# A change to a kernel

A Trainium2 kernel in raw Bass. Each change is traced through the code before it is run; then its result is given, and at the end why.

## The inputs

From the reference program:

~~~python
D_MODEL = 1024
BATCH = 1
SEQ = 512
DEPTH = 4
N_MIXERS = 3
EPS = 1e-6
CHUNK = 128
A_WIDTH = 2 * D_MODEL
A_GROUPS = 8
A_GROUP_DIM = A_WIDTH // A_GROUPS
HEAD_DIM = 128
B_HEADS = D_MODEL // HEAD_DIM
B_PATTERNS = ((128, 1), (512, 4), (2048, 16))
N_B_GROUPS = len(B_PATTERNS)
B_WIDTH = B_HEADS * HEAD_DIM
B_IN_WIDTH = 3 * N_B_GROUPS * B_WIDTH + B_WIDTH
ROPE_DIM = HEAD_DIM // 4
ROPE_THETA = 500000.0
POOL_SIZES = (2, 4, 8, 16)
N_POOL = len(POOL_SIZES)
C_WIDTH = 2 * D_MODEL
C_GROUP = C_WIDTH // N_POOL
N_A = (DEPTH + 2) // 3
N_B = (DEPTH + 1) // 3
N_C = DEPTH // 3
DEPTH_2 = 2
GRID_W = 64
CTX_LEN = 256
N_LAYERS_A = (DEPTH_2 + 2) // N_MIXERS
N_LAYERS_B = (DEPTH_2 + 1) // N_MIXERS
N_LAYERS_C = DEPTH_2 // N_MIXERS
N_MOD = 6
HEAD_DIM_2 = 64
N_HEADS = D_MODEL // (2 * HEAD_DIM_2)
V_HEAD_DIM = 2 * HEAD_DIM_2
Q_BLOCK = 128
ROPE_THETA_2 = 10000.0
D_FF = 4 * D_MODEL
HYENA_EMB_DIM = 33
HYENA_FILTER_ORDER = 64
HYENA_SHORT_WIDTH = 3
CONV_WIDTH = 31
def setup_inputs(seed=0):
    out = dict(first_inputs(seed))
    for name, value in second_inputs(seed + 1).items():
        if name != "x":
            out[name + "_2"] = value
    return out
def setup_inputs(seed=0):
    import zlib
    import numpy as np
    out = dict(_drawn_inputs(seed))
    spreads = {}
    factors = {'b_q_gain': 7.577,
     'b_k_gain': 6.677,
     'norm_mix_pre_2': 3.272,
     'norm_mix_post_2': 4.014,
     'norm_mlp_pre_2': 3.641,
     'norm_mlp_post_2': 4.183,
     'attn_lambda_2': 8.0,
     'attn_subln_2': 7.015,
     'hy_b_in_2': 5.621,
     'hy_b_short_2': 6.767,
     'hy_filt_freq_2': 5.085,
     'hy_b_out_2': 8.0}
    for name, (base, spread) in spreads.items():
        noise = np.random.default_rng([zlib.crc32(name.encode()), seed]).standard_normal(out[name].shape)
        drawn = base * np.exp(spread * noise) if base else spread * noise
        out[name] = jnp.asarray(drawn.astype(out[name].dtype))
    for name, factor in factors.items():
        out[name] = (out[name] * factor).astype(out[name].dtype)
    return out
~~~

## The kernel

This version passes the check below. Parts that the changes do not touch are left out, as marked.

~~~python
from contextlib import ExitStack
import numpy as np
import concourse.bass as bass
from concourse import mybir
F32 = mybir.dt.float32
F32R = mybir.dt.float32r
BF16 = mybir.dt.bfloat16
ALU = mybir.AluOpType
ACT = mybir.ActivationFunctionType
AX = mybir.AxisListType
P = 128
S = 512
D = 1024
KD = D // P
TT = S // P
# ... lines 16 to 42 left out
def flat_rows(ap):
    shape = ap.shape
# ... lines 45 to 49 left out
class Signal:
# ... lines 51 to 53 left out
    def did(self, *event):
        self.n += self.step
        self.at[event] = self.n
        return self.sem, self.step
    def also(self, *event):
        self.at[event] = self.n
    def of(self, *event):
        return self.sem, (self.counted[event] if self.counted is not None else 1)
# ... lines 62 to 64 left out
    def then_inc(self, *a):
        return self
    def wait_ge(self, *a):
        return self
    def sem_inc(self, *a):
        return self
    def matmul(self, *a, **k):
        return self
# ... lines 73 to 83 left out
def panels_of(I):
# ... lines 85 to 98 left out
    def mlp(L, l):
        for iq in range(4):
            for n in range(4):
                add(I["w_mlp_in_2"][l], 0, iq * D + n * 256, L, "i", iq, n)
            for n in range(4):
                add(I["w_mlp_out_2"][l], iq * KD, n * 256, L, "o", iq, n)
# ... lines 105 to 131 left out
    mlp("M0", 0)
# ... lines 133 to 137 left out
    mlp("M1", 1)
    return src, at
def setting(nc, ctx, I):
    E = Env()
    def sb(name, shape, dt=F32, st=ctx):
        return st.enter_context(nc.sbuf_tensor(name, shape, dt))
# ... lines 144 to 146 left out
    E.x = sb("x", [P, KD, S])
    E.Yh, E.Yl = phase(("Yh", [P, KD, S], F32R), ("Yl", [P, KD, S], F32R))
    E.xctx, E.kcF = phase(("xctx", [P, KD, CTX], F32), ("kcF", [P, 2, 2, 512], F32))
    _, E.wt1H, E.pwH = phase(("overYh", [P, KD, S], F32), ("wt1H", [P, TT, 512], F32), ("pwH", [P, 4, S], F32))
    sb("overY", [P, 2 * KD, S])
    E.Wr = sb("Wr", [P, 2, 2048])
    E.Wh, E.Wl = sb("Wh", [P, 2, 2048], F32R), sb("Wl", [P, 2, 2048], F32R)
    E.ones, E.ident = sb("ones", [P, P]), sb("ident", [P, P])
    E.PK = sb("PK", [P, NCOL])
    E.mod = sb("mod", [P, 112])
    E.GC = sb("GC", [P, 2, 5, KD])
    E.sc2 = sb("sc2", [P, KD, 2])
    E.eps = sb("eps", [P, 2])
    E.acc = sb("acc", [P, S])
    E.rc = sb("rc", [P, 2, TT])
# ... lines 162 to 168 stand in the diff
    E.kspec = nc.dram_tensor("kspec", (2, TT, P, D), F32).ap()
    sb("line", [P, 16])
    with ExitStack() as over:
        E.Ah, E.Al = sb("Ah", [P, KD, S], F32R, over), sb("Al", [P, KD, S], F32R, over)
        E.stage, E.rows = phase(("stage", [P, TT, D], F32), ("rows", [P, 4, P], F32))
        E.vA, E.wsT, E.bA, E.szA, E.modw, E.macc, E.ssA, E.vst = phase(
            ("vA", [P, TT, AW], F32), ("wsT", [P, 8, P], F32), ("bA", [P, 8, P], F32), ("szA", [P, 2, S], F32),
            ("modw", [P, 2, 2, 512], F32), ("macc", [P, 512], F32), ("ssA", [P, 16], F32), ("vst", [P, 2, S], F32))
        E.QB, E.KB, E.VB, E.maskB, E.PB, E.ropeB, E.onB, E.stB = phase(
            ("QB", [P, 3, 2, S], F32), ("KB", [P, 3, 2, S], F32), ("VB", [P, 3, TT, 256], F32),
            ("maskB", [P, 27 * P], BF16), ("PB", [P, 2304], F32), ("ropeB", [32, 2, S], F32), ("onB", [P, 2, P], F32),
            ("stB", [P, TT, 4], F32))
        E.xcC, E.s0C, E.s1C, E.Ch, E.Cl, E.szC, E.cntC = phase(
            ("xcC", [P, 2, S + 16], F32), ("s0C", [P, S + 16], F32), ("s1C", [P, S + 16], F32),
            ("Ch", [P, 4, S], F32R), ("Cl", [P, 4, S], F32R), ("szC", [P, 4, S], F32), ("cntC", [P, 4, S], F32))
        E.QD, E.KD, E.VD, E.Uh, E.Ul, E.PD, E.ropeD, E.stD = phase(
            ("QD", [P, 4, S], F32), ("KDt", [P, 4, S + CTX], F32), ("VD", [P, TT + CT, 512], F32),
            ("Uh", [P, KD, CTX], F32R), ("Ul", [P, KD, CTX], F32R), ("PD", [P, 2, S + CTX], F32),
            ("ropeD", [P, 2, S], F32), ("stD", [P, 24], F32))
        E.yt, = phase(("yt", [P, KD, S], F32))
        E.x0H, E.wH, _, E.uH = phase(("x0H", [P, KD, S], F32), ("wH", [P, KD, S], F32), ("over1", [P, 2, TT, 512], F32),
                                     ("uH", [P, 2, S + 2], F32))
        _, E.hdF, E.kF, E.hsF, E.hdiffF = phase(
            ("over2", [P, 4, S], F32), ("hdF", [64, 2, S], F32), ("kF", [64, S], F32),
            ("hsF", [P, TT, 512], F32), ("hdiffF", [P, TT, 512], F32))
    E.tabF, E.woF, E.dlF, E.zF, E.w2F, E.w1F, E.colF = phase(
        ("tabF", [P, 2, TT, 256], F32), ("woF", [64, 2 * D], F32), ("dlF", [P, D], F32), ("zF", [33, S], F32),
        ("w2F", [64, 2, 64], F32), ("w1F", [33, 64], F32), ("colF", [P, 16], F32))
    E.kS, E.yS, _, E.tabH, E.tabI, E.wt0H, E.soH = phase(
        ("kS", [P, 2, TT, 512], F32), ("yS", [P, 2, TT, 512], F32), ("over0", [P, 2 * KD, S], F32),
        ("tabH", [P, 2, TT, 256], F32), ("tabI", [P, 2, 2, 512], F32), ("wt0H", [P, TT, 512], F32),
        ("soH", [P, 512], F32))
    E.kS0 = E.Yh[:].bitcast(F32).rearrange("p (w f) n -> p w f n", w=2)
    E.p1D = E.rs[:].rearrange("p a n -> p (a n)")[:, 0:NK]
    E.wsr = E.vst[:].rearrange("p a n -> p (a n)").rearrange("p (g n) -> p g n", g=8)
    E.cst = E.QD[:].rearrange("p (t a) n -> p t (a n)", t=CT)
    E.lamD = E.PD[:, 0, 0:256].rearrange("p (a n) -> p a n", a=4)
    E.panels, E.at = panels_of(I)
    E.I = I
# ... lines 208 to 210 left out
def shift(E, l, c, k, ctx=False):
    o = (96 if ctx else 48 * l) + 8 * c
    return E.mod[:, o + k:o + k + 1]
def signals(E, sems, counted):
    E.signals = {n: Signal(s, step, counted and counted[n]) for n, (s, step) in sems.items()}
    E.T, E.X, E.HI, E.LO, E.A, E.V, E.G = (E.signals[n] for n in ("tile", "aux", "hi", "lo", "act", "dve", "pool"))
    E.RAW = [E.signals["raw0"], E.signals["raw1"]]
    E.MODW = [E.signals["modw0"], E.signals["modw1"]]
    E.STK = [E.signals["stk0"], E.signals["stk1"]]
# ... lines 220 to 222 left out
def sp_program(E, sp):
# ... lines 224 to 226 left out
    for p, src in enumerate(E.panels):
# ... lines 228 to 230 left out
        sp.dma_start(E.Wr[:, s, :].rearrange("p (k n) -> p k n", k=src.shape[1]), src).then_inc(*E.RAW[s].did(p))
def pool_program(E, pool):
    A, V, G, HI, LO, X = E.A, E.V, E.G, E.HI, E.LO, E.X
# ... lines 234 to 242 left out
    def norm(L, hi, lo, cols=S):
        for k in range(1, KD, 2):
            pool.wait_ge(*A.of("nh", L, k))
            pool.tensor_tensor(lo[:, k, :], tmp[:, k % 4, 0:cols], hi[:, k, :].bitcast(F32), ALU.subtract).then_inc(*G.did("h", L, k))
# ... lines 247 to 249 left out
    def mixer_a(L):
        norm(L, E.Ah, E.Al)
# ... lines 252 to 311 left out
    def mlp(L, zero):
        norm(L, E.Ah, E.Al)
        for iq in range(4):
            for n in range(4):
                begin(L, "i", iq, n)
            out(L, iq)
        post(L, zero)
# ... lines 319 to 334 left out
                pool.tensor_tensor(t, tmp[:, 3, :], ks, ALU.mult).then_inc(*G.did("H", "mr", half, fi))
                pool.tensor_tensor(mi, tmp[:, 2, :], ks, ALU.mult).then_inc(*G.did())
                pool.tensor_tensor(u, tmp[:, 3, :], kc, ALU.mult).then_inc(*G.did("H", "mi", half, fi))
# ... lines 338 to 340 left out
                pool.tensor_tensor(mi, mi, u, ALU.add).then_inc(*G.did("H", "mirror", half, fi))
# ... lines 342 to 352 left out
    norm("U", E.Uh, E.Ul, CTX)
# ... lines 354 to 356 left out
    mlp("M0", False)
    G.also("end", "M0")
    hyena()
    mlp("M1", False)
def pe_program(E, pe):
    T, X, A, V, G, LO = E.T, E.X, E.A, E.V, E.G, E.LO
    x, tmp, tmpf, sq, rc, ones, ident, psx, psf = E.x, E.tmp, E.tmpf, E.sq, E.rc, E.ones, E.ident, E.psx, E.psf
    Ah, Al, Yh, Yl = E.Ah, E.Al, E.Yh, E.Yl
    bank = [E.ps[b][:] for b in range(4)] + [psx[:, b, :] for b in range(4)]
    emptied = {}
    def into(b):
        if b in emptied:
            pe.wait_ge(*emptied[b])
# ... lines 370 to 374 left out
    def mm3(o, ah, al, bh, bl, first, last):
        pe.matmul(o, ah, bh, start=first, stop=False)
        pe.matmul(o, ah, bl, start=False, stop=False)
        return pe.matmul(o, al, bh, start=False, stop=last)
    def part(W, p, k, c0, c1, kt):
        return W[:, p % 2, :].rearrange("p (k n) -> p k n", k=kt)[:, k, c0:c1]
    def tile_f(p, n, hi, lo, b, event, emptied_by, ready=None, kt=KD, cols=S):
        into(b)
        for k in range(kt):
            if ready:
                pe.wait_ge(*ready(k))
            m = mm3(bank[b][:, 0:cols], part(E.Wh, p, k, n * P, n * P + P, kt), part(E.Wl, p, k, n * P, n * P + P, kt),
                    hi[:, k, :], lo[:, k, :], k == 0, k == kt - 1)
        m.then_inc(*T.did(*event))
        emptied[b] = emptied_by
    def tile_t(p, pair, hi, lo, b, event, emptied_by, ready=None):
        into(b)
        for j, t in enumerate(pair):
            for k in range(KD):
                if ready:
                    pe.wait_ge(*ready(k))
                m = mm3(bank[b][:, j * 256:(j + 1) * 256], hi[:, k, t * P:(t + 1) * P], lo[:, k, t * P:(t + 1) * P],
                        part(E.Wh, p, k, 0, 256, KD), part(E.Wl, p, k, 0, 256, KD), k == 0, k == KD - 1)
        m.then_inc(*T.did(*event))
        emptied[b] = emptied_by
# ... lines 400 to 403 left out
    def rms_sum(src, o, event, cols=S):
        for t in range(cols // P):
            m = pe.matmul(o[:, t:t + 1], src[:, t * P:(t + 1) * P], ones[:, 0:1], start=True, stop=True)
        m.then_inc(*X.did(*event))
    def rms_spread(o, event):
        for t in range(TT):
            m = pe.matmul(o[:, t * P:(t + 1) * P], rc[:, 0, t:t + 1].to_broadcast([P, P]), ident[:], start=True, stop=True)
        m.then_inc(*X.did(*event))
    def norm_sums(L, before):
        into(6)
        pe.wait_ge(*V.of("acc", before))
        rms_sum(E.acc, psx[:, 2, :], ("rsum", L))
        emptied[6] = A.of("rsq", L)
        into(7)
        pe.wait_ge(*V.of("rinv", L))
        rms_spread(psx[:, 3, :], ("spread", L))
        emptied[7] = V.of("nt", L, 7)
    def square_sum(k, event, cols=S):
        pe.matmul(psx[:, 2, 0:cols], ones[:], sq[:, k % 2, 0:cols], start=(k == 0), stop=(k == KD - 1)).then_inc(*X.did(*event))
    def out(L, half):
        for n in range(4):
# ... lines 425 to 429 left out
    def preamble():
        pe.wait_ge(*E.signals["ld_x"].of(TT - 1))
        pe.wait_ge(*E.signals["ld_ident"].of())
        pe.wait_ge(*V.of("ones"))
        for k in range(KD):
            b = k % 4
            into(b)
            for t in range(TT):
                m = pe.transpose(bank[b][:, t * P:(t + 1) * P], E.stage[:, t, k * P:(k + 1) * P], ident[:])
            m.then_inc(*X.did("x_t", k))
            emptied[b] = V.of("x", k)
            if k:
                pe.wait_ge(*A.of("xsq", k - 1))
                square_sum(k - 1, ("xss", k - 1))
        pe.wait_ge(*A.of("xsq", KD - 1))
        square_sum(KD - 1, ("summed", "A0"))
        emptied[6] = A.of("rsq", "A0")
        pe.wait_ge(*E.signals["ld_rows"].of(sum(len(p) for p in PACKS) - 1))
        off = 0
        for n, p in enumerate(PACKS):
            r = sum(c for _, c in p)
            m = pe.transpose(psx[:, 0, off:off + r], E.rows[0:r, n, :], ident[0:r, 0:r])
            off += r
        m.then_inc(*X.did("PK"))
        emptied[4] = V.of("PK")
    def mixer_a(L, j, before):
        if before:
            norm_sums(L, before)
        def mod_sum(nb):
            whos = (0, 1) if j == 0 and nb < 4 else (0,)
            if nb == 0:
                into(5)
            for who in whos:
                pe.wait_ge(*V.of("mac", L, nb, who))
                t = E.szA[:, 0, :] if who else E.macc[:]
                for r in range(4):
                    c = nb * 4 + 64 * who + r
                    m = pe.matmul(psx[:, 1, c:c + 1], t[:, r * P:(r + 1) * P], ones[:, 0:1], start=True, stop=True)
                m.then_inc(*X.did("modsum", L, nb, who))
        for n in range(8):
            p = begin(L, "v", n)
            for u in range(2):
                tile_t(p, (2 * u, 2 * u + 1), Ah, Al, 2 * (n % 2) + u, (L, "v", n, u), V.of(L, "v", n, u), h_ready(L) if n + u == 0 else None)
# ... lines 473 to 476 left out
        for g in range(8):
            b = 2 + g // 4
            into(4 + b)
            m = pe.transpose(psx[:, b, (g % 4) * P:(g % 4) * P + P], E.wsr[:, g, :], ident[:])
            if g % 4 == 3:
                m.then_inc(*X.did(L, "wsT", g // 4))
                emptied[4 + b] = V.of(L, "wsT", g // 4)
        for half in range(2):
            for q in range(4 * half, 4 * half + 4):
                p = begin(L, "z", q)
                for f in range(2):
                    tile_f(p, f, Ah, Al, f, (L, "z", q, f), A.of(L, "z", q, f))
                used(p)
                for f in range(2):
                    into(4 + 2 * f)
                    pe.wait_ge(*V.of(L, "vs", q, f))
                    for t in range(TT):
                        m = pe.matmul(psx[:, 2 * f, t * P:(t + 1) * P], E.vst[:, f, t * P:(t + 1) * P], E.wsT[:, q, :], start=True, stop=True)
                    m.then_inc(*X.did(L, "mix", q, f))
                    emptied[4 + 2 * f] = V.of(L, "mixr", q, f)
                p = begin(L, "u", q)
                for f in range(2):
                    tile_f(p, f, Ah, Al, 2 + f, (L, "u", q, f), V.of(L, "yu", q, f))
# ... lines 500 to 504 left out
        emptied[5] = V.of("mod", L)
    def mixer_b():
# ... lines 507 to 509 left out
        def ssq(i, t):
            r = t % 2
            into(6 + r)
            pe.wait_ge(*A.of("B", "sq", i, t))
            pe.matmul(psx[:, 2 + r, :], ones[:], sq[:, r, :], start=True, stop=True).then_inc(*X.did("B", "ssq", i, t))
# ... lines 515 to 561 left out
        def back(i, u):
# ... lines 563 to 565 left out
            pe.transpose(bank[1][:, j * P:(j + 1) * P], onB[:, u % 2, :], ident[:]).then_inc(*X.did("B", "back", i, u))
            if j == TT - 1:
                emptied[1] = V.of("B", "yz", i, hh)
        for i in range(4):
# ... lines 570 to 590 left out
            for f in range(2):
                tile_f(p, f, Ah, Al, (nb + f) % 4, ("B", "z", i, f), A.of("B", "z", i, f))
# ... lines 593 to 609 left out
    def mixer_c():
        norm_sums("C", "B")
        for g in range(4):
            for part_, by in (("x", "xc"), ("z", "z")):
                for n in range(2):
                    p = begin("C", part_, g, n)
                    for f in range(2):
                        c = 2 * n + f
                        tile_f(p, f, Ah, Al, c, ("C", part_, g, c), A.of("C", by, g, c), h_ready("C") if g + c == 0 and part_ == "x" else None)
# ... lines 619 to 627 left out
    def filters():
        pe.wait_ge(*E.signals["ld_f"].of(11))
        for j in range(3):
            lhs, rhs = (E.w1F[:], E.zF[:]) if j == 0 else (E.w2F[:, j - 1, :], E.hdF[:, (j - 1) % 2, :])
            into(4)
            if j:
                pe.wait_ge(*A.of("F", "hd", j - 1))
            pe.matmul(psx[0:64, 0, :], lhs, rhs, start=True, stop=True).then_inc(*X.did("F", "l", j))
            emptied[4] = V.of("F", "a", j)
            for k in range(3 * j, min(3 * j + 3, KD)):
# ... lines 638 to 640 left out
                into(b)
                for t in range(CT):
                    m = pe.transpose(bank[b][:, t * P:(t + 1) * P], E.cst[:, t, k * P:(k + 1) * P], ident[:])
                m.then_inc(*X.did("F", "ct", k))
                emptied[b] = V.of("F", "cx", k)
                if k == 0:
                    into(6)
                pe.wait_ge(*A.of("F", "csq", k))
                square_sum(k, ("F", "css", k) if k < KD - 1 else ("summed", "U"), CTX)
        emptied[6] = A.of("rsq", "U")
        pe.wait_ge(*A.of("F", "hd", 2))
        hd = E.hdF[:, 0, :].rearrange("p (i e) -> p e i", e=2)
        for half in range(2):
            c0 = half * 512
            for t in range(TT):
                into(4)
                into(5)
                at = hd[:, t // 2, t % 2 * P:(t % 2 + 1) * P]
                pe.matmul(psx[:, 0, :], at, E.woF[:, c0:c0 + 512], start=True, stop=True)
                pe.matmul(psx[:, 1, :], at, E.woF[:, D + c0:D + c0 + 512], start=True,
                          stop=True).then_inc(*X.did("F", "w", half, t))
                emptied[4], emptied[5] = V.of("F", "m1", half, t), V.of("F", "m2", half, t)
            pe.wait_ge(*V.of("F", "hs", half, TT - 1))
            for fi in range(2):
                for w, src in ((0, E.hsF), (1, E.hdiffF)):
                    for e in range(2):
                        into(2 * w + e)
                        for k in (2 * e, 2 * e + 1):
                            m = pe.matmul(bank[2 * w + e], E.tabF[:, w, k, fi * P:(fi + 1) * P], src[:, k, :], start=(k == 2 * e), stop=(k == 2 * e + 1))
                        emptied[2 * w + e] = V.of("F", "kc", half, fi, w)
                    m.then_inc(*X.did("F", "k", half, fi, w))
    def post(L, last):
        into(7)
        pe.wait_ge(*V.of("acc", L))
        rms_sum(E.acc, psx[:, 3, :], ("rsum2", L))
        pe.wait_ge(*V.of("rinv2", L))
        rms_spread(psx[:, 3, :], ("spread2", L))
# ... lines 678 to 688 stand in the diff
        def scores(i, u):
            h, j = D_UNITS[u]
            for p in range(2):
                into(4 + 2 * p)
                into(5 + 2 * p)
# ... lines 694 to 697 left out
                emptied[4 + 2 * p] = emptied[5 + 2 * p] = A.of("D", "exp", i, u, p)
        def flip(i, u):
            into(0)
            pe.wait_ge(*V.of("D", "cmb", i, u))
            for t in range(4):
                m = pe.transpose(bank[0][:, t * P:(t + 1) * P], PD[:, u % 2, t * P:(t + 1) * P], ident[:])
            m.then_inc(*X.did("D", "f0", i, u))
            emptied[0] = A.of("D", "e0", i, u)
            into(1)
            for t in range(2):
                m = pe.transpose(bank[1][:, t * P:(t + 1) * P], PD[:, u % 2, (4 + t) * P:(5 + t) * P], ident[:])
            m.then_inc(*X.did("D", "f1", i, u))
            emptied[1] = V.of("D", "e1", i, u)
        def values(i, u):
            h, j = D_UNITS[u]
            c, b = 2 * (u % 2), 2 + h % 2
            if j == 0:
                into(b)
            for t in range(6):
# ... lines 717 to 720 left out
                m = pe.matmul(bank[b][:, j * P:(j + 1) * P], VD[:, t, h * P:(h + 1) * P], tmpf[:, c * S + t * P:c * S + (t + 1) * P],
                              start=(t == 0), stop=(t == 5))
            m.then_inc(*X.did("D", "pv", i, u))
        def sums(i, h):
            pe.wait_ge(*A.of("D", "hc", i, h))
            rms_sum(sq[:, 0, :], bank[2 + h % 2], ("D", "rs", i, h))
        def spread(i, h):
            pe.wait_ge(*V.of("D", "ri", i, h))
            rms_spread(bank[2 + h % 2], ("D", "sp", i, h))
            emptied[2 + h % 2] = V.of("D", "yn", i, h)
        for i in range(2):
            for n in range(2):
                p = begin("D", "q", i, n)
                for f in range(2):
                    c = 2 * n + f
                    tile_f(p, f, Ah, Al, c, ("D", "q", i, c), A.of("D", "q", i, c), h_ready("D") if i + c == 0 else None)
                used(p)
            for n in range(2):
                p = begin("D", "k", i, n)
                for f in range(2):
                    c = 2 * n + f
                    tile_f(p, f, Ah, Al, 2 * f, ("D", "kl", i, c), A.of("D", "kl", i, c))
                    tile_f(p, f, E.Uh, E.Ul, 2 * f + 1, ("D", "kc", i, c), V.of("D", "kc", i, c), h_ready("U") if i + c == 0 else None, cols=CTX)
                used(p)
            for n in range(2):
                p = begin("D", "v", i, n)
                for u, (pair, hi, lo) in enumerate((((0, 1), E.Uh, E.Ul), ((0, 1), Ah, Al), ((2, 3), Ah, Al))):
                    tile_t(p, pair, hi, lo, u, ("D", "v", i, n, u), V.of("D", "v", i, n, u))
# ... lines 749 to 751 left out
            for n in range(len(D_UNITS) + 3):
# ... lines 753 to 760 left out
                if n >= 6 and (n - 3) % 4 == 3:
                    spread(i, (n - 3) // 4)
            X.also("D", "end", i)
        T.also("h_end", "D")
        out("D", 0)
        post("D", False)
    def mlp(L, last):
        for iq in range(4):
            for n in range(4):
                p = begin(L, "i", iq, n)
                for f in range(2):
                    c = 2 * n + f
                    tile_f(p, f, Ah, Al, c % 4, (L, "i", iq, c), A.of(L, "relu", iq, c), h_ready(L) if iq + c == 0 else None)
                used(p)
            if iq == 3:
                T.also("h_end", L)
            out(L, iq)
        post(L, last)
    def hyena():
        nb = 0
        for m in range(4):
            for part_ in range(3):
                p = begin("H", "i", m, part_)
                for f in range(2):
                    tile_f(p, f, Ah, Al, (nb + f) % 4, ("H", "i", m, part_, f), A.of("H", "u", m, part_, f), h_ready("H") if nb + f == 0 else None)
                used(p)
                nb += 2
        T.also("h_end", "H")
        wt, spectrum = (E.wt0H, E.wt1H), (E.yS, E.kS)
        def turned(half):
            for k in range(TT):
                into(k)
                pe.wait_ge(*V.of("H", "w", 4 * half + k))
                w = E.wH[:, 4 * half + k, :].rearrange("p (i e) -> p e i", e=2)
                for t in range(TT):
                    m = pe.transpose(bank[k][:, t * P:(t + 1) * P], w[:, t // 2, t % 2 * P:(t % 2 + 1) * P], ident[:])
                m.then_inc(*X.did("H", "t", half, k))
                emptied[k] = V.of("H", "wt", half, k)
        def forward(half, fi, b0):
            for w in range(2):
                for e in range(2):
                    b = b0 + 2 * w + e
                    into(b)
                    for k in (2 * e, 2 * e + 1):
                        m = pe.matmul(bank[b], E.tabH[:, w, k, fi * P:(fi + 1) * P], wt[half][:, k, :], start=(k == 2 * e), stop=(k == 2 * e + 1))
                    emptied[b] = V.of("H", "pre", half, fi)
            m.then_inc(*X.did("H", "f", half, fi))
        def back(half, n, b):
            into(b)
            for e in range(2):
                for w in range(2):
                    for fi in range(2):
                        m = pe.matmul(bank[b][:, e * 256:(e + 1) * 256], spectrum[half][:, e, 2 * w + fi, n * P:(n + 1) * P],
                                      E.tabI[:, w, fi, e * 256:(e + 1) * 256], start=(w + fi == 0), stop=(w + fi == 2))
            m.then_inc(*X.did("H", "b", half, n))
            emptied[b] = V.of("H", "br", half, n)
# ... lines 817 to 833 left out
    def output():
        for t in range(TT):
            for q in range(2):
                b = (2 * t + q) % 4
                into(b)
                if t == 0:
                    pe.wait_ge(*V.of("px", "M1", 4 * q + 2))
                    pe.wait_ge(*G.of("px", "M1", 4 * q + 3))
                for k in range(4):
                    m = pe.transpose(bank[b][:, k * P:(k + 1) * P], x[:, 4 * q + k, t * P:(t + 1) * P], ident[:])
                m.then_inc(*X.did("O", t, q))
                emptied[b] = V.of("O", t, q)
# ... lines 846 to 861 left out
    mlp("M0", False)
    end("M0")
    hyena()
    mlp("M1", True)
    output()
def act_program(E, act):
    T, X, A, V, G, HI, RAW, MODW, STK = E.T, E.X, E.A, E.V, E.G, E.HI, E.RAW, E.MODW, E.STK
    x, tmp, tmpf, sq, rc, rs, psx, psf, ps, eps, acc = E.x, E.tmp, E.tmpf, E.sq, E.rc, E.rs, E.psx, E.psf, E.ps, E.eps, E.acc
# ... lines 870 to 880 left out
            split(p + 1)
    def gate(before):
        act.wait_ge(*T.of("end", before))
        act.wait_ge(*X.of("end", before))
        act.wait_ge(*V.of("end", before))
# ... lines 886 to 898 stand in the diff
            t = tmp[:, k % 4, 0:cols]
            act.wait_ge(*V.of("nt", L, k))
            if bias:
                act.activation(hi[:, k, :], t, ACT.Identity, bias=bias(k)).then_inc(*A.did("nh0", L, k))
                act.activation(t, t, ACT.Identity, bias=bias(k)).then_inc(*A.did("nh", L, k))
            else:
                act.activation(hi[:, k, :], t, ACT.Copy).then_inc(*A.did("nh", L, k))
    def out(L, half, squares, src, before):
        for n in range(4):
            begin(L, "o", half, n)
            if squares:
                for f in range(2):
# ... lines 911 to 914 left out
                    act.activation(sq[:, c % 2, :], src[:, c, :], ACT.Square).then_inc(*A.did(L, "osq", c))
    def preamble():
# ... lines 917 to 925 left out
        act.wait_ge(*V.of("eps"))
        for k in range(KD):
# ... lines 928 to 930 left out
            act.activation(sq[:, k % 2, :], x[:, k, :], ACT.Square).then_inc(*A.did("xsq", k))
# ... lines 932 to 934 left out
    def mixer_a(L, j, before, y_before):
# ... lines 936 to 943 left out
        norm(L, E.Ah, before, summed=None if before else L)
# ... lines 945 to 949 left out
        for n in range(8):
# ... lines 951 to 954 left out
            for u in range(2):
# ... lines 956 to 959 left out
                for jj in range(2):
# ... lines 961 to 963 left out
                    act.activation(sq[:, jj, 0:256], ps[b][:, jj * 256:(jj + 1) * 256], ACT.Square,
                                   accum_out=ssA[:, 4 + 4 * q + t:5 + 4 * q + t]).then_inc(*A.did(L, "vq", n, t))
        act.wait_ge(*V.of("ss", L, 7))
        act.activation(ssA[:, 12:16], ssA[:, 0:4], ACT.Sqrt, bias=eps[:, 0:1], scale=1.0 / AW).then_inc(*A.did(L, "vrms"))
# ... lines 968 to 991 left out
    def mixer_b():
# ... lines 993 to 996 left out
        scale = 1.0 / float(np.sqrt(P))
# ... lines 998 to 1002 left out
        def sqrt(i, t):
# ... lines 1004 to 1007 left out
            act.activation(rs[:, r, :], psx[:, 2 + r, :], ACT.Sqrt, bias=eps[:, 0:1], scale=1.0 / P).then_inc(*A.did("B", "sqrt", i, t))
# ... lines 1009 to 1014 left out
        for i in range(4):
            t = 0
            for g in range(3):
                for qk in range(2):
                    begin("B", "qk", i, g, qk)
                    for f in range(2):
# ... lines 1021 to 1028 left out
                        act.activation(sq[:, t % 2, :], ps[b][:], ACT.Square).then_inc(*A.did("B", "sq", i, t))
# ... lines 1030 to 1041 left out
            for f in range(2):
                act.wait_ge(*T.of("B", "z", i, f))
                act.wait_ge(*X.of("B", "ssq", i, 10 + f))
                act.activation(sq[:, f, :], ps[2 + f][:], ACT.Silu).then_inc(*A.did("B", "z", i, f))
# ... lines 1046 to 1118 left out
    def filters():
# ... lines 1120 to 1127 left out
        for j in range(3):
            act.wait_ge(*V.of("F", "arg", j))
            act.activation(E.hdF[:, j % 2, :], tmp[0:64, 0, :], ACT.Sin).then_inc(*A.did("F", "hd", j))
            for k in range(3 * j, min(3 * j + 3, KD)):
# ... lines 1132 to 1134 left out
                act.activation(sq[:, k % 2, 0:CTX], E.xctx[:, k, :], ACT.Square).then_inc(*A.did("F", "csq", k))
# ... lines 1136 to 1138 left out
        for half in range(2):
            c0 = half * 512
            for t in range(TT):
                if half + t:
                    act.wait_ge(*V.of("F", "m2", *((half, t - 1) if t else (half - 1, TT - 1))))
                act.activation(tmp[:, 0, :], E.dlF[:, c0:c0 + 512], ACT.Exp, scale=colF[:, 4 + t:5 + t]).then_inc(*A.did("F", "dec", half, t))
            for fi in range(2):
                for w in range(2):
# ... lines 1147 to 1149 left out
                    act.activation(sq[:, w, :], ps[2 * w + 1][:], ACT.Copy).then_inc(*A.did("F", "odd", half, fi, w))
# ... lines 1151 to 1154 left out
    def post(L, last):
        inverse(psx[:, 3, :], D, ("rsum2", L), ("rsq2", L))
        A.also("post_in", L)
        if last:
            return
        for k in range(KD):
            act.wait_ge(*(G if k % 2 else V).of("px", L, k))
            if k >= 2:
                act.wait_ge(*X.of("pss", L, k - 2))
            act.activation(sq[:, k % 2, :], x[:, k, :], ACT.Square).then_inc(*A.did("psq", L, k))
    def attention():
        QD, KDt, PD, stD, p1D = E.QD, E.KD, E.PD, E.stD, E.p1D
        gate("F")
        norm("D", E.Ah, "A3", lambda k: shift(E, 0, 0, k), None)
        act.wait_ge(*V.of("lam", 1))
        act.activation(stD[:, 18:20], stD[:, 16:18], ACT.Exp).then_inc(*A.did("lam"))
        def exp(i, u, p):
# ... lines 1172 to 1183 left out
            act.activation(p1D if p else PD[:, u % 2, :], psf[:, c:c + NK], ACT.Exp, bias=stD[:, o + 2 + p:o + 3 + p], scale=0.125,
                           accum_out=stD[:, o + 4 + p:o + 5 + p]).then_inc(*A.did("D", "exp", i, u, p))
        for i in range(2):
# ... lines 1187 to 1203 left out
            for n in range(len(D_UNITS) + 3):
# ... lines 1205 to 1212 left out
                if 1 <= n <= len(D_UNITS) and (n - 1) % 4 == 3:
# ... lines 1214 to 1218 left out
                    act.activation(sq[:, 0, :], ps[b][:], ACT.Square).then_inc(*A.did("D", "hs", i, h))
                    act.activation(acc[:], ps[b][:], ACT.Copy).then_inc(*A.did("D", "hc", i, h))
                if n >= 5 and (n - 2) % 4 == 3:
                    h = (n - 2) // 4
                    inverse(ps[2 + h % 2][:], P, ("D", "rs", i, h), ("D", "rq", i, h))
                if n >= 6 and (n - 3) % 4 == 3:
                    h = (n - 3) // 4
                    act.wait_ge(*V.of("D", "yn", i, h))
                    if i + h == 0:
                        act.wait_ge(*T.of("A3", "o", 1, 7))
                        act.wait_ge(*STK[0].of(1, 1))
                        act.wait_ge(*STK[1].of(1, 1))
# ... lines 1231 to 1238 stand in the diff
                for c in (2 * n, 2 * n + 1):
                    b = c % 4
                    act.wait_ge(*T.of(L, "i", iq, c))
                    if c >= 4:
                        act.wait_ge(*V.of(L, "y", iq, c - 4))
                    elif iq:
                        act.wait_ge(*V.of(L, "y", iq - 1, c + 4))
                    elif c == 0:
                        act.wait_ge(*V.of("h", L, 6))
                        act.wait_ge(*G.of("h", L, 7))
                    act.activation(tmp[:, b, :], ps[b][:], ACT.Relu).then_inc(*A.did(L, "relu", iq, c))
                    act.wait_ge(*V.of(L, "sqr", iq, c))
                    if c == 0:
                        act.wait_ge(*T.of(*((L, "o", iq - 1, 7) if iq else ({"M0": "D", "M1": "H"}[L], "o", 0, 7))))
                    act.activation(Yh[:, c, :], tmp[:, b, :], ACT.Copy).then_inc(*A.did(L, "yh", iq, c))
            out(L, iq, iq == 3, E.yt, L)
        post(L, last)
    def hyena():
        LDH = E.signals["ld_h"]
        gate("M0")
        act.wait_ge(*STK[0].of(1, 1))
        act.wait_ge(*STK[1].of(1, 1))
        for w in range(2):
            act.dma_start(E.tabH[:, w, :, :], I["k_tabs"][w].rearrange("(k p) n -> p k n", p=P)).then_inc(*E.signals["ld_tab"].did(w))
        for w in range(2):
# ... lines 1264 to 1270 stand in the diff
                begin("H", "i", m, part)
                for f in range(2):
                    b, r = c % 4, c % 2
                    act.wait_ge(*T.of("H", "i", m, part, f))
# ... lines 1275 to 1278 left out
                    act.activation(E.uH[:, r, 1:S + 1], ps[b][:], ACT.Identity,
                                   bias=pk(E, "hy_b_in_2", part * KD + 2 * m + f)).then_inc(*A.did("H", "u", m, part, f))
# ... lines 1281 to 1284 left out
        for half in range(2):
            for fi in range(2):
                co, so = (psx[:, 1, :], psx[:, 3, :]) if half != fi else (ps[1][:], ps[3][:])
# ... lines 1288 to 1313 left out
    mixer_c()
    A.also("end", "C")
    mixer_a("A3", 1, "C", ("C", "o", 1, 7))
    A.also("end", "A3")
    filters()
# ... lines 1319 to 1329 stand in the diff
    T, X, A, V, G, MODW = E.T, E.X, E.A, E.V, E.G, E.MODW
    x, tmp, sq, rc, rs, psx, psf, ps, eps, acc, mod, GC, yt = (
        E.x, E.tmp, E.sq, E.rc, E.rs, E.psx, E.psf, E.ps, E.eps, E.acc, E.mod, E.GC, E.yt)
    Yh, Yl = E.Yh, E.Yl
    def gate(before):
# ... lines 1335 to 1340 left out
    def inverse(asked, event):
        dve.wait_ge(*A.of(*asked))
        dve.reciprocal(rc[:, 0, 0:TT], rc[:, 0, 0:TT]).then_inc(*V.did(*event))
    def norm(L, gain, hi, lo, summed=True, src=x, cols=S):
        if summed:
            r = rs[:, 0, 0:cols]
            dve.wait_ge(*A.of("rsq", L))
            dve.reciprocal(r, r).then_inc(*V.did("rinv", L))
            dve.wait_ge(*V.of("rinv", L))
        else:
            r = psx[:, 3, 0:cols]
            inverse(("rsq", L), ("rinv", L))
            dve.wait_ge(*X.of("spread", L))
        def low(k):
            dve.wait_ge(*A.of("nh", L, k))
            dve.tensor_tensor(lo[:, k, :], tmp[:, k % 4, 0:cols], hi[:, k, :].bitcast(F32), ALU.subtract).then_inc(*V.did("h", L, k))
        for k in range(KD):
            if k >= 4 and k % 2:
                dve.wait_ge(*G.of("h", L, k - 4))
            dve.scalar_tensor_tensor(tmp[:, k % 4, 0:cols], src[:, k, :], gain(k), r, ALU.mult, ALU.mult).then_inc(*V.did("nt", L, k))
            if k % 2:
                low(k - 1)
# ... lines 1363 to 1373 left out
    def square(L, c):
        dve.wait_ge(*A.of(L, "osq", c))
        dve.wait_ge(*(V.of("acc1", L, c - 1) if c else V.of("acc0", L)))
        dve.tensor_tensor(acc[:], acc[:], sq[:, c % 2, :], ALU.add).then_inc(*V.did("acc1", L, c))
    def out_y(L, half, bias=None, add=None, squares=True):
# ... lines 1379 to 1381 left out
        for c in range(8):
# ... lines 1383 to 1387 left out
            elif bias:
                dve.tensor_scalar(yt[:, c, :], p, pk(E, bias, c), None, ALU.add).then_inc(*V.did(L, "o", half, c))
# ... lines 1390 to 1395 left out
    def low(src, k, hi_done, event):
        dve.wait_ge(*hi_done)
        dve.tensor_tensor(Yl[:, k, :], src, Yh[:, k, :].bitcast(F32), ALU.subtract).then_inc(*V.did(*event))
    def rope(q, cs, spare, event):
        t = spare[0:q.shape[0], :]
# ... lines 1401 to 1404 left out
        dve.tensor_tensor(q, q, cs[:, 0, :], ALU.mult).then_inc(*V.did(*event))
        return t
    def preamble():
        dve.memset(E.ones[:], 1.0).then_inc(*V.did("ones"))
        dve.memset(eps[:], EPS).then_inc(*V.did("eps"))
# ... lines 1410 to 1413 left out
        dve.tensor_copy(E.PK[:], psx[:, 0, 0:NCOL]).then_inc(*V.did("PK"))
    def mixer_a(L, j, layer, before):
# ... lines 1416 to 1458 left out
        for g in range(2):
            dve.wait_ge(*X.of(L, "wsT", g))
            dve.tensor_copy(wsT[:, 4 * g:4 * g + 4, :].rearrange("p g n -> p (g n)"), psx[:, 2 + g, :]).then_inc(*V.did(L, "wsT", g))
# ... lines 1462 to 1494 left out
        dve.tensor_tensor(mod[:, 48 * j:48 * j + 48], psx[:, 1, 0:48], E.PK[:, bc:bc + 48], ALU.add).then_inc(*V.did("mod", L))
        if j == 0:
            dve.tensor_tensor(mod[:, 96:112], psx[:, 1, 64:80], E.PK[:, bc:bc + 16], ALU.add).then_inc(*V.did("mod", L))
    def mixer_b():
# ... lines 1499 to 1501 left out
        scale = 1.0 / float(np.sqrt(P))
# ... lines 1503 to 1523 left out
        def scores(i, u):
# ... lines 1525 to 1533 left out
            dve.tensor_scalar(stB[:, j, 1:2], stB[:, j, 0:1], -scale, None, ALU.mult).then_inc(*V.did("B", "nm", i, u))
            dve.wait_ge(*A.of("B", "exp", i, u))
            dve.reciprocal(stB[:, j, 3:4], stB[:, j, 2:3]).then_inc(*V.did("B", "rcp", i, u))
        def y(i, hh):
            dve.wait_ge(*X.of("B", "back", i, 4 * hh + 3))
            dve.wait_ge(*A.of("B", "z", i, hh))
            dve.tensor_tensor(rs[:, hh, :], ps[1][:], sq[:, hh, :], ALU.mult).then_inc(*V.did("B", "yz", i, hh))
# ... lines 1541 to 1613 left out
    def merged_gains():
        def mcol(l, c, ctx=False):
# ... lines 1616 to 1618 left out
        for l in range(2):
            for w, name, c in ((0, "norm_mix_pre_2", 1), (1, "norm_mix_post_2", 2), (2, "norm_mlp_pre_2", 4), (3, "norm_mlp_post_2", 5)):
                g = E.PK[:, COL[name] + KD * l:COL[name] + KD * l + KD]
                dve.scalar_tensor_tensor(GC[:, l, w, :], mcol(l, c), 1.0 if w % 2 == 0 else 0.0, g, ALU.add, ALU.mult).then_inc(*V.did())
        g = E.PK[:, COL["norm_mix_pre_2"]:COL["norm_mix_pre_2"] + KD]
        dve.scalar_tensor_tensor(GC[:, 0, 4, :], mcol(0, 1, True), 1.0, g, ALU.add, ALU.mult).then_inc(*V.did())
        dve.tensor_scalar(GC[:, 1, 4, 0:1], pk(E, "attn_subln_2", 0), 1.0 - LAM_INIT, None, ALU.mult).then_inc(*V.did("gains"))
        dve.wait_ge(*V.of("gains"))
    def filters():
# ... lines 1628 to 1632 left out
        for j in range(3):
            dve.wait_ge(*X.of("F", "l", j))
            dve.tensor_scalar(a, psx[0:64, 0, :], colF[0:64, j:j + 1], colF[0:64, 3:4], ALU.add, ALU.mult).then_inc(*V.did("F", "a", j))
# ... lines 1636 to 1650 left out
        for half in range(2):
            for t in range(TT):
# ... lines 1653 to 1658 left out
                dve.tensor_tensor(tmp[:, 1, :], psx[:, 0, :], tmp[:, 0, :], ALU.mult).then_inc(*V.did("F", "m1", half, t))
                if t == 0:
                    dve.scalar_tensor_tensor(tmp[:, 2, :], psx[:, 1, :], colF[:, 8:9], tmp[:, 0, :], ALU.mult, ALU.mult).then_inc(*V.did("F", "m2", half, t))
                else:
                    dve.tensor_tensor(tmp[:, 2, :], psx[:, 1, :], tmp[:, 0, :], ALU.mult).then_inc(*V.did("F", "m2", half, t))
# ... lines 1664 to 1674 left out
    def post(L, which, last, zero):
        l = 1 if L in ("H", "M1") else 0
        inverse(("rsq2", L), ("rinv2", L))
        dve.wait_ge(*X.of("spread2", L))
        for k in range(KD):
# ... lines 1680 to 1682 left out
            dve.scalar_tensor_tensor(t, yt[:, k, :], GC[:, l, which, k:k + 1], psx[:, 3, :], ALU.mult, ALU.mult).then_inc(*V.did("pt", L, k))
# ... lines 1684 to 1686 left out
    def attention():
# ... lines 1688 to 1690 left out
        norm("D", lambda k: GC[:, 0, 0, k:k + 1], E.Ah, E.Al, False)
# ... lines 1692 to 1712 left out
                dve.tensor_scalar(stD[:, o + 2 + p:o + 3 + p], stD[:, o + p:o + p + 1], -0.125, None, ALU.mult).then_inc(*V.did("D", "nm", i, u, p))
# ... lines 1714 to 1716 left out
            dve.tensor_tensor(stD[:, o + 7:o + 8], stD[:, o + 7:o + 8], nlam, ALU.mult).then_inc(*V.did("D", "st", i, u))
# ... lines 1718 to 1723 left out
            dve.scalar_tensor_tensor(a, a, stD[:, o + 6:o + 7], p1D, ALU.mult, ALU.add).then_inc(*V.did("D", "cmb", i, u))
        for i in range(2):
# ... lines 1726 to 1732 left out
                dve.tensor_copy(KDt[:, c, 0:CTX], ps[2 * (c % 2) + 1][:, 0:CTX]).then_inc(*V.did("D", "kc", i, c))
# ... lines 1734 to 1739 left out
            for n in range(len(D_UNITS) + 3):
# ... lines 1741 to 1748 left out
                    dve.tensor_copy(tmp[:, 2 * (n % 2) + 1, 0:256], ps[1][:, 0:256]).then_inc(*V.did("D", "e1", i, n))
                if n >= 5 and (n - 2) % 4 == 3:
                    h = (n - 2) // 4
                    inverse(("D", "rq", i, h), ("D", "ri", i, h))
                if n >= 6 and (n - 3) % 4 == 3:
                    h = (n - 3) // 4
                    dve.wait_ge(*X.of("D", "sp", i, h))
                    dve.wait_ge(*A.of("D", "hc", i, h))
                    dve.scalar_tensor_tensor(acc[:], acc[:], GC[:, 1, 4, 0:1], ps[2 + h % 2][:], ALU.mult, ALU.mult).then_inc(*V.did("D", "yn", i, h))
# ... lines 1758 to 1765 stand in the diff
                dve.wait_ge(*A.of(L, "relu", iq, c))
                dve.tensor_tensor(t, t, t, ALU.mult).then_inc(*V.did(L, "sqr", iq, c))
                low(t, c, A.of(L, "yh", iq, c), (L, "y", iq, c))
            out_y(L, iq, add=(lambda c: V.of(L, "o", iq - 1, c)) if iq else (lambda c: G.of("yz", zeroed, c)), squares=iq == 3)
        post(L, 3, last, False)
    def hyena():
        uH, x0H, wH, kS0, kS, pwH = E.uH, E.x0H, E.wH, E.kS0, E.kS, E.pwH
        gate("M0")
# ... lines 1774 to 1780 stand in the diff
            for part in range(3):
                for f in range(2):
                    r, n = c % 2, 2 * m + f
                    t = tmp[:, f if part == 1 else 2 + f, :]
                    tap = [pk(E, "hy_w_short_2", i * 3 * KD + part * KD + n) for i in range(3)]
# ... lines 1786 to 1790 left out
                    dve.scalar_tensor_tensor(t if part else x0H[:, n, :], uH[:, r, 2:S + 2], tap[2], t, ALU.mult, ALU.add).then_inc(*V.did("H", "ur", c))
                    if part == 2:
                        dve.wait_ge(*V.of("H", "ur", c))
                        dve.tensor_tensor(wH[:, n, :], tmp[:, f, :], t, ALU.mult).then_inc(*V.did("H", "w", n))
# ... lines 1795 to 1800 left out
                dve.tensor_copy(wt[half][:, :, k * P:(k + 1) * P], ps[k][:].rearrange("p (t n) -> p t n", t=TT)).then_inc(*V.did("H", "wt", half, k))
        def product(half, fi, banks):
# ... lines 1803 to 1806 left out
            r, i, t, u = sq[:, 0, :], sq[:, 1, :], rs[:, 0, :], rs[:, 1, :]
# ... lines 1808 to 1833 left out
        low_banks, high_banks = [ps[b][:] for b in range(4)], [psx[:, b, :] for b in range(4)]
# ... lines 1835 to 1853 left out
        out_y("H", 0, bias="hy_b_out_2")
# ... lines 1855 to 1865 left out
    mixer_c()
    V.also("end", "C")
    mixer_a("A3", 1, 3, "C")
    V.also("end", "A3")
    filters()
# ... lines 1871 to 1881 stand in the diff
    with ExitStack() as ctx:
        E = setting(nc, ctx, I)
        E.out = out
        sems = {n: (ctx.enter_context(nc.semaphore(n)), step) for n, step in SIGNALS}
        E.pins = ctx.enter_context(nc.semaphore("pins"))
        ctx.enter_context(nc.Block())
# ... lines 1888 to 1948 left out
def kernel(**inputs):
# ... lines 1950 to 1955 left out
    for name, a in given.items():
        arrays[f"in_{name}_dram"] = a
        aps[name] = nc.dram_tensor(f"in_{name}_dram", a.shape, mybir.dt.from_np(a.dtype), kind="ExternalInput").ap()
# ... lines 1959 to 1962 left out
~~~

## The check

Each version is built for the chip and then run in the instruction-level simulator with its race detector on. The run must end, and the outputs must be finite and agree with the reference within bounds. A version can fail by a data race, a semaphore race, a deadlock, NaN or inf, wrong values, a read of memory that it has not written, or a refusal by the build. The simulator fills memory that was never written with NaN and refuses most reads of bytes that still belong to an earlier tile. The race detector takes semaphore waits and drains, with what follows from them, as order. Queue order serves between TensorE's matmuls and transposes, except in the row-tile case below; on another engine it does not order a compute instruction's write after an earlier compute instruction's read, whatever the distance. It also counts as data races, when nothing orders them, two engines on one PSUM bank and 32-partition quadrant, reads included; two matmuls from different row tiles of one tiling mode into one bank and quadrant; and two Pool instructions in which different Q7 cores both read or both write the same 16 partitions, the cores being counted from each operand's start partition. A wait on an engine's compute instruction covers its earlier compute instructions. Most reads of SBUF or PSUM bytes last written under another tensor's name are refused, padding included.

## Change 1, to the kernel above

~~~diff
--- before.py
+++ after.py
@@ -162,7 +162,8 @@
     E.rs = sb("rs", [P, 2, S])
     E.sq = sb("sq", [P, 2, S])
     E.tmp = sb("tmp", [P, 4, S])
-    E.ps = [ctx.enter_context(nc.psum_tensor(f"ps{b}", [P, S], F32)) for b in range(4)]
+    E.ps4 = ctx.enter_context(nc.psum_tensor("ps", [P, 4, S], F32))
+    E.ps = [E.ps4[:, b, :] for b in range(4)]
     E.psx = ctx.enter_context(nc.psum_tensor("psx", [P, 4, S], F32))
     E.psf = E.psx[:].rearrange("p b n -> p (b n)")
     E.tmpf = E.tmp[:].rearrange("p b n -> p (b n)")
@@ -678,11 +679,20 @@
         emptied[7] = V.of("pt", L, 7)
         if last:
             return
-        into(6)
+        after = {"D": "M0", "M0": "H", "H": "M1"}[L]
+        for t in range(TT):
+            into(t)
         for k in range(KD):
             pe.wait_ge(*A.of("psq", L, k))
-            square_sum(k, ("pss", L, k) if k < KD - 1 else ("summed", L + "+"))
-        emptied[6] = A.of("rsq", {"D": "M0", "M0": "H", "H": "M1"}[L])
+            for t in range(TT):
+                m = pe.matmul(bank[t][:, 0:1], sq[:, k % 2, t * P:(t + 1) * P], ones[:, 0:1], start=(k == 0), stop=(k == KD - 1))
+            m.then_inc(*X.did(*(("pss", L, k) if k < KD - 1 else ("rsum", after))))
+        for t in range(TT):
+            emptied[t] = A.of("rsq", after)
+        into(7)
+        pe.wait_ge(*V.of("rinv", after))
+        rms_spread(psx[:, 3, :], ("spread", after))
+        emptied[7] = V.of("nt", after, 7)
     def attention():
         QD, KDt, VD, PD = E.QD, E.KD, E.VD, E.PD
         norm_sums("D", "A3")
@@ -886,13 +896,13 @@
         act.wait_ge(*G.of("end", before))
     def inverse(o, n_feat, done, event):
         act.wait_ge(*X.of(*done))
-        act.activation(rc[:, 0, 0:TT], o[:, 0:TT], ACT.Sqrt, bias=eps[:, 0:1], scale=1.0 / n_feat).then_inc(*A.did(*event))
+        act.activation(rc[:, 0, 0:TT].rearrange("p (t a) -> p t a", a=1) if len(o.shape) == 3 else rc[:, 0, 0:TT], o[:, :, 0:1] if len(o.shape) == 3 else o[:, 0:TT], ACT.Sqrt, bias=eps[:, 0:1], scale=1.0 / n_feat).then_inc(*A.did(*event))
     def norm(L, hi, free, bias=None, summed=True, cols=S):
         if summed:
             act.wait_ge(*X.of("summed", summed))
             act.activation(rs[:, 0, 0:cols], psx[:, 2, 0:cols], ACT.Sqrt, bias=eps[:, 0:1], scale=1.0 / D).then_inc(*A.did("rsq", L))
         else:
-            inverse(psx[:, 2, :], D, ("rsum", L), ("rsq", L))
+            inverse(E.ps4[:] if L in ("M0", "H", "M1") else psx[:, 2, :], D, ("rsum", L), ("rsq", L))
         if free:
             act.wait_ge(*T.of("h_end", free))
         for k in range(KD):
@@ -1231,8 +1241,8 @@
                     act.activation(Yh[:, 4 * i + h, :], acc[:], ACT.Copy).then_inc(*A.did("D", "yh", i, h))
         out("D", 0, True, E.yt, "D")
         post("D", False)
-    def mlp(L, l, summed, last):
-        norm(L, E.Ah, {"M0": "D", "M1": "H"}[L], lambda k: shift(E, l, 3, k), summed)
+    def mlp(L, l, last):
+        norm(L, E.Ah, {"M0": "D", "M1": "H"}[L], lambda k: shift(E, l, 3, k), None)
         for iq in range(4):
             for n in range(4):
                 begin(L, "i", iq, n)
@@ -1264,7 +1274,7 @@
             act.dma_start(E.tabI[:, w, :, :], I["k_tabi"][w].rearrange("(k p) n -> p k n", p=P)).then_inc(*E.signals["ld_tab"].did(2 + w))
         for w in range(2):
             act.dma_start(E.kS0[:, w, :, :], E.kspec[w, :, :, 0:512].rearrange("f p n -> p f n")).then_inc(*LDH.did(w))
-        norm("H", E.Ah, "M0", lambda k: shift(E, 1, 0, k), "M0+")
+        norm("H", E.Ah, "M0", lambda k: shift(E, 1, 0, k), None)
         c = 0
         for m in range(4):
             for part in range(3):
@@ -1319,11 +1329,11 @@
     A.also("end", "F")
     attention()
     A.also("end", "D")
-    mlp("M0", 0, "D+", False)
+    mlp("M0", 0, False)
     A.also("end", "M0")
     hyena()
     A.also("end", "H")
-    mlp("M1", 1, "H+", True)
+    mlp("M1", 1, True)
     A.also("end", "M1")
     output()
 def dve_program(E, dve):
@@ -1758,8 +1768,8 @@
                     low(acc[:], 4 * i + h, A.of("D", "yh", i, h), ("D", "y", 0, 4 * i + h))
         out_y("D", 0)
         post("D", 1, False, True)
-    def mlp(L, l, summed, zeroed, last):
-        norm(L, lambda k: GC[:, l, 2, k:k + 1], E.Ah, E.Al)
+    def mlp(L, l, zeroed, last):
+        norm(L, lambda k: GC[:, l, 2, k:k + 1], E.Ah, E.Al, False)
         for iq in range(4):
             for c in range(8):
                 t = tmp[:, c % 4, :]
@@ -1774,7 +1784,7 @@
         for r in range(2):
             dve.memset(uH[:, r, 0:1], 0.0).then_inc(*V.did())
             dve.memset(uH[:, r, S + 1:S + 2], 0.0).then_inc(*V.did("H", "edge"))
-        norm("H", lambda k: GC[:, 1, 0, k:k + 1], E.Ah, E.Al)
+        norm("H", lambda k: GC[:, 1, 0, k:k + 1], E.Ah, E.Al, False)
         dve.wait_ge(*G.of("h", "H", 7))
         c = 0
         for m in range(4):
@@ -1871,11 +1881,11 @@
     V.also("end", "F")
     attention()
     V.also("end", "D")
-    mlp("M0", 0, "D+", "D", False)
+    mlp("M0", 0, "D", False)
     V.also("end", "M0")
     hyena()
     V.also("end", "H")
-    mlp("M1", 1, "H+", "H", True)
+    mlp("M1", 1, "H", True)
     V.also("end", "M1")
     output()
 def build(nc, I, out):
~~~

### Trace

1. Hunks, in order.
   - `setting`: four tensors `ps0..ps3` become one PSUM tensor `ps` [P,4,S]. `E.ps[b]` becomes its slice, one 2 KiB bank each.
   - PE `post`: the all-ones `square_sum` into bank 6 becomes one-column sums into column 0 of banks 0..3. Then comes a spread into bank 7. X events become `("rsum", after)` and `("spread", after)`; `("summed", L + "+")` goes.
   - ACT `inverse`: it accepts a 3-D source and reads `o[:, :, 0:1]`.
   - ACT `norm`: layers M0, H and M1 pass `E.ps4[:]`.
   - ACT `mlp`/`hyena` and DVE `mlp`/`hyena`: these norms take the unsummed branch, and call signatures lose `summed`.

2. The PSUM tensor. [P,4,512] fp32 is 8192 bytes per partition, four banks, as before; `psx` takes the other four. `E.ps[b]` is now an access pattern, and uses such as `ps[b][:]` and `ps[2*w+1][:]` slice a pattern again, as `bank[b][:, ...]` does on `psx[:, b, :]` entries. Total and bank split are unchanged.

3. New matmuls in `post`. For t = 0..3 and k = 0..7, `bank[t][:, 0:1]` receives lhsT `sq[:, k % 2, t*P:(t+1)*P]` and rhs `ones[:, 0:1]`. Start is at k = 0 and stop at k = 7. Do four open groups clear each other's bits? The Trainium skill's PSUM page says a first matmul clears the bits of the whole bank holding its output, on the quadrants written. Each t has its own bank, so the groups stay independent. Over k the total is the sum over 1024 features for each of 128 tokens, which matches `scale=1.0 / D`.

4. Are banks 0..3 free at that point? `for t in range(TT): into(t)` waits for whatever `emptied` holds for each. The body of `out` is left out, so its entries are unseen; the waits cover each recorded reader. After the sums, `emptied[t] = A.of("rsq", after)` makes the next `tile_f` in banks 0..3 wait for ACT's read.

5. The ACT read. `act.wait_ge(*X.of(*done))` with done `("rsum", "M0")` follows the k = 7, t = 3 matmul, which covers the earlier ones. Input is `ps4[:, :, 0:1]`, [P,4,1], with partition first and a step of 512 elements along the same partition. Output is `rc[:, 0, 0:4]` viewed [P,4,1]. Shapes agree, and the source is fp32 PSUM, legal for ScalarE.

6. Is overwriting `rc` ordered against the earlier `spread2` read by PE? `spread2` matmuls precede the `rsum` matmul on PE, and the X wait covers them. DVE's reciprocal waits for A `rsq`, and PE waits for V `rinv`. Bank 7 is retaken through `into(7)`, which waits V `("pt", L, 7)`. `emptied[7]` then becomes V `("nt", after, 7)`, the last DVE read. These links hold.

7. `sq` slots: ACT waits X `("pss", L, k - 2)` before writing slot k % 2; those events still exist for k = 0..6. Bank 6 no longer gets an entry from this place; its former one stays in `emptied`, and nothing in the new `post` writes that bank.

8. Now the new cross-engine wait in `post`: PE stops at `pe.wait_ge(*V.of("rinv", after))` inside the earlier layer's `post`. Previously the last thing PE did there was `summed`, needing only A `psq`. So question: can ACT and DVE reach the next layer's norm while PE is still inside this layer's `post`?

9. First trip, L = "D", after = "M0". ACT runs `post("D", False)`, then `mlp("M0", 0, False)`, whose first act is `norm`, with `inverse` waiting for X `("rsum", "M0")`. No gate stands in between. DVE goes from `post("D", ...)` into `norm("M0")` and waits A `("rsq", "M0")`. PE gets `rinv` and goes on. This transition completes.

10. Middle trip, L = "M0", after = "H". ACT's next call is `hyena()`, which opens with `gate("M0")`, printed as `act.wait_ge(*T.of("end", before))`, `act.wait_ge(*X.of("end", before))` and two more. Only later does it call `norm("H", ...)`, which produces A `("rsq", "H")`.

11. What count is X `("end", "M0")`? On PE the program is `mlp("M0", False)`, `end("M0")`, `hyena()`. The body of `end` is left out. But X is incremented by PE, the printed `mlp` and the `post` shown set no "end" event on X, and the call right after `mlp` bears that name. `also` records `self.at[event] = self.n`, the count reached so far. At that call, X has already been advanced by `m.then_inc(*X.did(*event))` in `rms_spread(psx[:, 3, :], ("spread", "H"))`, which now sits at the end of `post("M0")`. Before the change the last X step there was `("summed", "M0+")`.

12. Following the cycle by hand. After the eighth trip of k, PE has posted `("rsum", "H")`; call that X value N. PE passes `into(7)` and waits for V `("rinv", "H")`. The spread would raise X to N + 1, and `("end", "M0")` is N + 1. ACT has finished `post("M0")` and waits at `gate("M0")` for X ≥ N + 1. A `("rsq", "H")` comes from `norm("H")` behind that gate. DVE's `inverse(("rsq", "H"), ("rinv", "H"))` waits for it, so `rinv` never comes and the spread never issues. PE waits for DVE, DVE for ACT, ACT for PE.

13. Does anything break the cycle? Another X increment could lift the count to N + 1, but every printed X step is PE's, and PE is stopped. DVE's own `gate("M0")` body is left out and not needed for the cycle. Elsewhere the spread is issued in `norm_sums` at the head of the following layer, after the previous layer's end mark; the new code is the place that moves it in front of one.

14. Last trip, L = "H", after = "M1". ACT `mlp` starts with `norm` directly, as in the D trip, so no gate intervenes. For M1, `if last: return` skips the block.

15. Weighing: the sums, shapes, banks and `rc` ordering come out sound. The transition M0 to hyena has a closed wait cycle on every schedule, since it rests on program order and semaphore counts only. The one unseen link is the body of `end`. Forecast: the attention and M0 layers run, then PE, ACT and DVE stop for ever at the start of hyena, a deadlock.

Verdict before the run: it deadlocks (chance of passing: 6 in 100).

### Result

The version deadlocked.

~~~text
DeadlockException: Deadlock detected!
simulate(): machine quiescent with 33 timeline(s) still parked — deadlock:
  core 0 I-14853: parked on SemWait { wait: SyncWait { sync_type: semaphore, id: 105, ant_name: Some("dve"), wait_mode: sem_ge_imm, wait_value: Some(1874), wait_reg: None }, receive_overhead_ns: 29 }
  core 0 I-20570: parked on SemWait { wait: SyncWait { sync_type: semaphore, id: 101, ant_name: Some("aux"), wait_mode: sem_ge_imm, wait_value: Some(562), wait_reg: None }, receive_overhead_ns: 4 }
  core 0 I-25378: parked on SemWait { wait: SyncWait { sync_type: semaphore, id: 101, ant_name: Some("aux"), wait_mode: sem_ge_imm, wait_value: Some(562), wait_reg: None }, receive_overhead_ns: 11 }
  core 0 I-26656: parked on SemWait { wait: SyncWait { sync_type: semaphore, id: 104, ant_name: Some("act"), wait_mode: sem_ge_imm, wait_value: Some(822), wait_reg: None }, receive_overhead_ns: 35 }
[cut]
~~~

## Trying a fix

Step 12 found this cycle. The `dve` wait for 1874 is PE's for `("rinv", "H")`; `aux` 562 is likely N + 1, the end mark at ACT's gate and another. The spread must follow that mark; each next layer's head supplies this.

~~~diff
--- before.py
+++ after.py
@@ -690,8 +690,9 @@
         for t in range(TT):
             emptied[t] = A.of("rsq", after)
+    def carried(L):
         into(7)
-        pe.wait_ge(*V.of("rinv", after))
-        rms_spread(psx[:, 3, :], ("spread", after))
-        emptied[7] = V.of("nt", after, 7)
+        pe.wait_ge(*V.of("rinv", L))
+        rms_spread(psx[:, 3, :], ("spread", L))
+        emptied[7] = V.of("nt", L, 7)
     def attention():
         QD, KDt, VD, PD = E.QD, E.KD, E.VD, E.PD
@@ -776,4 +777,5 @@
         post("D", False)
     def mlp(L, last):
+        carried(L)
         for iq in range(4):
             for n in range(4):
@@ -788,4 +790,5 @@
         post(L, last)
     def hyena():
+        carried("H")
         nb = 0
         for m in range(4):
~~~

With the spread at the head of `mlp` and `hyena`, the end mark of M0 counts only up to `("rsum", "H")`, which needs nothing behind the gate. ACT and DVE can then produce `rsq` and `rinv`, and PE spreads into bank 7 after `("pt", L, 7)`. The number of X steps is unchanged. The remaining risk is a left-out wait or bank reader in `out` or hyena that the deadlock hid; the printed orders around `rc`, `sq` and banks 0 to 3 hold. Chance of passing: 85 in 100.

The patched version passed the check.

The pass confirms that the spread under M0's end mark closed the cycle; the patched version was not run on a chip. It is a cure: the same spreads follow the same `rinv` waits, only no longer counted under M0's end mark. Given up is the spread's place inside `post`. The D to M0 and H to M1 moves share the run and are not proven needed, since ACT's `mlp` has no gate. The try's reading of aux 562 rests on left-out lines.

## Why change 1 failed

The rule is read from the code, with the body of `end` left out: `gate("M0")` waits for the aux count that PE has recorded when `end("M0")` is called, so everything that `post("M0")` increments on X lies under that mark. Before the change, `post` ended on `("summed", ...)`, which needs only ACT's `psq`, posted before the gate.

The Trainium skill's page on hangs lists unsatisfiable semaphore waits as a cause, so a chip would hang too; not run.

The trace in hindsight. Right outcome, right cause. Steps 10 to 12 decided it. Step 11 rested on the left-out body of `end`; the pass with the spread moved behind that call agrees with its reading. Step 12 places DVE at `inverse`; its gate body is left out, and the second aux wait may be DVE's own gate instead, which the message does not settle and the cycle does not need. Step 9's reading that the D to M0 transition completes fits a stop at the M0 to H one, though the message names no layer. The sums, banks and `rc` order of steps 3 to 6 were kept by the patched version.

To carry over. When work for the next layer is moved to the end of the previous one, check whether its wait depends on an engine that first passes a gate on the mark recorded after that work.
